# A change to a kernel

A Trainium2 kernel in raw Bass. Each change is traced through the code before it is run; then its result is given, and at the end why.

## The inputs

From the reference program:

~~~python
D_MODEL = 1024
BATCH = 1
SEQ = 1024
DEPTH = 1
N_META = 16
NORM_EPS = 1e-6
RWKV_HEADS = 16
RWKV_HEAD_DIM = 64
RWKV_WIDTH = RWKV_HEADS * RWKV_HEAD_DIM
DECAY_LORA = 64
AAA_LORA = 64
GATE_LORA = 128
RWKV_GN_EPS = 64e-5
RWKV_COLS = 3 * RWKV_WIDTH + DECAY_LORA + AAA_LORA + GATE_LORA
DIFF_HEADS = 8
DIFF_HEAD_DIM = 64
DIFF_V_DIM = 2 * DIFF_HEAD_DIM
DIFF_QK_WIDTH = DIFF_HEADS * 2 * DIFF_HEAD_DIM
DIFF_V_WIDTH = DIFF_HEADS * DIFF_V_DIM
DIFF_COLS = 2 * DIFF_QK_WIDTH + DIFF_V_WIDTH
ROPE_THETA = 500000.0
ROPE_DIM = DIFF_HEAD_DIM // 4
Q_BLOCK = 128
GATE_COLS = 2 * D_MODEL
IN_COLS = RWKV_COLS + DIFF_COLS + GATE_COLS
N_GROUPS = 4
EXPERTS_PER_GROUP = 8
N_EXPERTS = N_GROUPS * EXPERTS_PER_GROUP
TOP_K = 2
EXPERT_FF = 512
MOE_BLOCK = 128
kernel_name = 'hybrid_rwkv7_diffattn_hmoe'
~~~

The reference program's inputs, by name, type and shape:

~~~text
x: float32 [1, 1024, 1024]
meta_tokens: float32 [16, 1024]
norm1_w: float32 [1, 1024]
w_in: float32 [1, 1024, 8448]
rwkv_mu: float32 [1, 3328]
rwkv_w0: float32 [1, 1024]
rwkv_w2: float32 [1, 64, 1024]
rwkv_a0: float32 [1, 1024]
rwkv_a2: float32 [1, 64, 1024]
rwkv_g2: float32 [1, 128, 1024]
rwkv_k_k: float32 [1, 1024]
rwkv_k_a: float32 [1, 1024]
rwkv_r_k: float32 [1, 16, 64]
rwkv_ln_w: float32 [1, 1024]
rwkv_ln_b: float32 [1, 1024]
q_norm_w: float32 [1, 64]
k_norm_w: float32 [1, 64]
lambda_q1: float32 [1, 64]
lambda_k1: float32 [1, 64]
lambda_q2: float32 [1, 64]
lambda_k2: float32 [1, 64]
diff_subln_w: float32 [1, 128]
w_branch_rwkv: float32 [1, 1024, 1024]
w_branch_diff: float32 [1, 1024, 1024]
w_out: float32 [1, 1024, 1024]
norm2_w: float32 [1, 1024]
router_group_w: float32 [1, 1024, 4]
router_group_b: float32 [1, 4]
router_expert_w: float32 [1, 1024, 32]
router_expert_b: float32 [1, 32]
expert_w_gate: float32 [1, 32, 1024, 512]
expert_w_up: float32 [1, 32, 1024, 512]
expert_w_down: float32 [1, 32, 512, 1024]
~~~

## The kernel

This version passes the check below. Parts that the changes do not touch are left out, as marked.

~~~python
import math
from contextlib import ExitStack
import numpy as np
import concourse.bass as bass
from concourse import mybir
F32 = mybir.dt.float32
F32R = mybir.dt.float32r
I32 = mybir.dt.int32
U32 = mybir.dt.uint32
ALU = mybir.AluOpType
ACT = mybir.ActivationFunctionType
AX = mybir.AxisListType
META, SEQ, D = 16, 1024, 1024
T = META + SEQ
TT = 104
NT = T // TT
# ... lines 17 to 26 left out
ROPE, THETA = DD // 4, 500000.0
OPEN = 16
# ... lines 29 to 33 left out
    def __init__(self, eng, sem, start=0):
        self.eng, self.sem, self.n = eng, sem, start
# ... lines 36 to 40 left out
    def sb(name, shape, dt=F32):
        return st.enter_context(nc.sbuf_tensor(name, shape, dt))
# ... lines 43 to 45 left out
    def sem(name, first=OPEN):
        sems.append((nc.alloc_semaphore(name), first))
        return sems[-1][0]
# ... lines 49 to 56 left out
def constants(nc, c):
    with ExitStack() as st:
        sb, ps, sem, begin = scope(nc, st)
        zeroed = sem("ident_zeroed")
        block = begin()
        @block.gpsimd
        def _(pool):
            nc.gpsimd.memset(c.eps[:], EPS).then_inc(zeroed, 1)
            nc.gpsimd.memset(c.ident[:], 0.0).then_inc(zeroed, 1)
            pool.wait_ge(zeroed, 2 + OPEN)
            nc.gpsimd.affine_select(out=c.ident[:], in_=c.ident[:], compare_op=ALU.not_equal, fill=1.0,
                                    base=0, pattern=[[-1, 128]], channel_multiplier=1).then_inc(zeroed, 1)
            pool.wait_ge(zeroed, 3 + OPEN)
def norm1(nc, c):
    with ExitStack() as st:
        sb, ps, sem, begin = scope(nc, st)
# ... lines 73 to 94 left out
        def _(sp):
# ... lines 96 to 99 left out
            with sp.Fori(1, NT // 2) as i:
                for s in range(2):
                    sp.wait_ge(h_used, 2 * i + s - 1 + OPEN)
                    sp.dma_start(h[:, s, :], c.x[0, bass.ds((2 * i + s) * TT - META, TT), :]).then_inc(h_in[s], 16)
        @block.scalar
        def _(act):
            with act.Fori(0, NT // 2) as i:
                for s in range(2):
                    act.wait_ge(h_in[s], 16 * i + (32 if s == 0 else 16) + OPEN)
                    nc.scalar.activation(sq[:], h[:, s, :], ACT.Square,
                                         accum_out=ms[:, s:s + 1]).then_inc(sq_done, 1)
                    act.wait_ge(sq_done, 2 * i + s + 1 + OPEN)
                    nc.scalar.activation(rs[:, s:s + 1], ms[:, s:s + 1], ACT.Sqrt, bias=c.eps[0:TT, :],
                                         scale=1.0 / D).then_inc(rs_done, 1)
                    act.wait_ge(scaled, 4 * i + 2 * s + 2 + OPEN)
                    nc.scalar.copy(c.uH[:, :, bass.ds((2 * i + s) * TT, TT)], v[:, s]).then_inc(high, 1)
        @block.vector
        def _(dve):
            dve.wait_ge(w_in, 16 + OPEN)
            with dve.Fori(0, NT // 2) as i:
                for s in range(2):
# ... lines 121 to 133 left out
                    here = bass.ds((2 * i + s) * TT, TT)
# ... lines 135 to 137 left out
        def _(pe):
            with pe.Fori(0, NT // 2) as i:
                for s in range(2):
                    pe.wait_ge(u_done, 2 * i + s + 1 + OPEN)
                    pe.wait_ge(scaled, 4 * i + OPEN)
                    for k in range(KD):
                        last = nc.tensor.transpose(pt[:, s, k // 4, (k % 4) * TT:(k % 4 + 1) * TT],
                                                   u[:, s, k::KD], c.ident[0:TT, 0:TT])
                    last.then_inc(t_done, 1)
def project_features(nc, c):
    with ExitStack() as st:
        sb, ps, sem, begin = scope(nc, st)
# ... lines 150 to 161 left out
        zeroed = sem("pf_zeroed")
# ... lines 163 to 167 left out
        def _(pool):
            nc.gpsimd.memset(zero[:], 0.0).then_inc(zeroed, 1)
        @block.sync
        def _(sp):
            for s in range(2):
                sp.dma_start(w[:, s], w_v[:, :, s * 128:s * 128 + 128]).then_inc(w_ready[s], 16)
            sp.wait_ge(zeroed, 1 + OPEN)
            with sp.Fori(NE, NBLK) as n:
                sp.dma_start(c.yD[bass.ds(n * SLOTS, SLOTS), :], zero[:]).then_inc(cleared, 16)
            for lo, hi, shift in ((1, RI, 0), (RI, RI + GI, GATE_COL - RWKV_COLS)):
                with sp.Fori(lo, hi) as i:
                    for s in range(2):
                        sp.wait_ge(low[s], i + OPEN)
                        sp.dma_start(w[:, s], w_v[:, :, bass.ds((2 * i + s) * 128 + shift, 128)]).then_inc(w_ready[s], 16)
# ... lines 182 to 201 left out
        def split_high(act, s, i):
            act.wait_ge(w_ready[s], 16 * i + 16 + OPEN)
            act.wait_ge(product[s], i + OPEN)
            nc.scalar.copy(wH[:, s], w[:, s]).then_inc(high[s], 1)
# ... lines 206 to 209 left out
        def _(act):
            split_high(act, 0, 0)
            split_high(act, 1, 0)
            with act.Fori(0, RI + GI) as i:
                read_out(act, 0, i)
                nc.scalar.copy(ev[:, 0, :].rearrange("p (n t) -> p n t", n=NCOL),
                               acc[:, 0, :, 0:CW]).then_inc(copied[0], 1)
                for s in range(2):
                    act.wait_ge(copied[s], i + 1 + OPEN)
                    split_high(act, s, i + 1)
                    act.dma_start(c.pT[bass.ds(2 * i + s, 1)].rearrange("o p t -> (o p) t"),
# ... lines 221 to 233 left out
def project_heads(nc, c):
    NB = 2 * D // 512
    G = 512 // DD
    with ExitStack() as st:
        sb, ps, sem, begin = scope(nc, st)
# ... lines 239 to 254 left out
        tp = ps("ph_tp", [128, 2, 512])
# ... lines 256 to 268 left out
        turned = sem("ph_turned")
# ... lines 270 to 275 left out
        U = 2 * NT
# ... lines 277 to 279 left out
        def _(sp):
# ... lines 281 to 284 left out
            with sp.Fori(0, NB + 2) as i:
                sp.wait_ge(low, i + OPEN)
                sp.dma_start(w[:], w_v[:, :, bass.ds(i * 512 + DIFF_COL, 512)]).then_inc(w_ready, 16)
# ... lines 288 to 293 left out
        def split_high(act, b, blk):
            act.wait_ge(w_ready, 16 * blk + 16 + OPEN)
            nc.scalar.copy(wH[:, b], w[:]).then_inc(high, 1)
# ... lines 297 to 300 left out
        def _(pe):
            def turn(i, u):
                pe.wait_ge(roped, U * i + u + 1 + OPEN)
                pe.wait_ge(staged, (U * i + u) // 1 - 1 + OPEN) if u >= 2 else pe.wait_ge(staged, U * i + OPEN)
                for k in range(4):
                    last = nc.tensor.transpose(tp[:, u % 2, k * TT:(k + 1) * TT],
                                               qn[:, u % 2, k * 128:(k + 1) * 128], c.ident[0:TT, 0:TT])
                last.then_inc(turned, 1)
            with pe.Fori(0, NI) as i:
                for u in range(U):
                    b, t = divmod(u, NT)
# ... lines 312 to 315 left out
                    if u >= 1:
                        turn(i, u - 1)
                turn(i, U - 1)
            pe.wait_ge(normed, QK + OPEN)
            for u in range(U):
                b, t = divmod(u, NT)
# ... lines 322 to 327 left out
        def _(act):
            def stage(i, u):
                b, t = divmod(u, NT)
                act.wait_ge(turned, U * i + u + 1 + OPEN)
                if t == 0:
                    act.wait_ge(stored[b], 16 * i + OPEN)
                nc.scalar.copy(stg[:, b, :, t * TT:(t + 1) * TT],
                               tp[:, u % 2, 0:4 * TT].rearrange("p (k t) -> p k t", k=4)).then_inc(staged, 1)
                if t == NT - 1:
                    act.wait_ge(staged, U * i + u + 1 + OPEN)
                    act.dma_start(c.qkT[bass.ds(8 * i + 4 * b, 4)].rearrange("k p t -> p k t"),
# ... lines 339 to 341 left out
            with act.Fori(0, NI) as i:
                for u in range(U):
# ... lines 344 to 349 left out
                    nc.scalar.activation(rs[:, s, :], ms[:, s, :], ACT.Sqrt, bias=c.eps[0:TT, :],
# ... lines 351 to 356 left out
            for u in range(U):
                b, t = divmod(u, NT)
# ... lines 359 to 361 left out
                nc.scalar.copy(vst[:, u % 2, :], acc[:, u % 2, :]).then_inc(v_copied, 1)
# ... lines 363 to 367 left out
        def _(dve):
# ... lines 369 to 373 left out
            for part in range(2):
                with dve.Fori(part * (NI // 2), (part + 1) * (NI // 2)) as i:
                    ch = Chain(dve, vec, 2 * U * i)
                    for u in range(U):
# ... lines 378 to 383 left out
                        if u >= 2:
                            dve.wait_ge(turned, U * i + u - 1 + OPEN)
                        else:
                            dve.wait_ge(turned, U * i + OPEN)
# ... lines 388 to 395 left out
        def _(pool):
            pool.wait_ge(tables, 64 + OPEN)
            with pool.Fori(0, NI) as i:
                ch = Chain(pool, rope_step, 3 * U * i)
                for u in range(U):
                    b, t = divmod(u, NT)
                    pool.wait_ge(normed, U * i + u + 1 + OPEN)
                    q3 = qn[:, u % 2, :].rearrange("p (g d) -> p g d", g=G)
                    h = ROPE // 2
                    cs = cos[:, t, :].unsqueeze(1).to_broadcast([TT, G, ROPE])
                    sn = sin[:, t, :].unsqueeze(1).to_broadcast([TT, G, ROPE])
                    ch(nc.gpsimd.tensor_tensor(ra[:], q3[:, :, 0:ROPE], cs, ALU.mult))
                    ch(nc.gpsimd.tensor_tensor(rb[:, :, 0:h], q3[:, :, h:ROPE], sn[:, :, 0:h], ALU.mult))
                    ch(nc.gpsimd.tensor_tensor(rb[:, :, h:ROPE], q3[:, :, 0:h], sn[:, :, h:ROPE], ALU.mult))
                    nc.gpsimd.tensor_tensor(q3[:, :, 0:ROPE], ra[:], rb[:], ALU.add).then_inc(roped, 1)
                    pool.wait_ge(roped, U * i + u + 1 + OPEN)
# ... lines 412 to 418 stand in the diff
        lams = sb("at_lams", [TT, 4, DD])
        lj = sb("at_lj", [TT, 2, DD])
        ls = sb("at_ls", [TT, 2])
        le = sb("at_le", [TT, 2])
        nlam = sb("at_nlam", [TT, 1])
        nmx = sb("at_nmx", [TT, 2, 2])
# ... lines 425 to 431 stand in the diff
        osq = sb("at_osq", [TT, 128])
        S = [ps(f"at_S{n}", [TT, 1536]) for n in range(2)]
        tp = ps("at_tp", [TT, 512])
        pv = ps("at_pv", [TT, 512])
        tables = sem("at_tables")
        lam_sum = sem("at_lam_sum")
# ... lines 438 to 443 stand in the diff
        maxed = [sem(f"at_maxed{n}") for n in range(2)]
        exped = [sem(f"at_exped{n}") for n in range(2)]
        mixed = sem("at_mixed")
        turned = sem("at_turned")
        moved = sem("at_moved")
        pv_done = sem("at_pv_done")
        o_done = sem("at_o_done")
        squared = sem("at_squared")
# ... lines 452 to 454 left out
        U = 2 * NT
        GR = [-(-(t + 1) // 4) for t in range(NT)]
        BEFORE = [sum(GR[u2 % NT] for u2 in range(u)) for u in range(U + 1)]
        NG = BEFORE[U]
        @block.sync
        def _(sp):
            for j, src in enumerate((c.lambda_q1, c.lambda_k1, c.lambda_q2, c.lambda_k2)):
                sp.dma_start(lams[:, j, :], src.to_broadcast([TT, DD])).then_inc(tables, 16)
# ... lines 463 to 469 stand in the diff
        def _(pool):
            nc.gpsimd.memset(mask[:], 0.0).then_inc(mask_made, 1)
# ... lines 472 to 521 stand in the diff
            for j in range(2):
                nc.vector.tensor_tensor_reduce(out=lj[:, j, :], in0=lams[:, 2 * j, :], in1=lams[:, 2 * j + 1, :],
                                               scale=1.0, scalar=0.0, op0=ALU.mult, op1=ALU.add,
                                               accum_out=ls[:, j:j + 1]).then_inc(lam_sum, 1)
            dve.wait_ge(lam_exp, 1 + OPEN)
            LAMBDA0 = 0.8 - 0.6
            ch = Chain(dve, vec)
            ch(nc.vector.tensor_tensor(nlam[:], le[:, 1:2], le[:, 0:1], ALU.subtract))
            ch(nc.vector.tensor_scalar(nlam[:], nlam[:], -LAMBDA0, None, ALU.add))
            dve.wait_ge(mask_made, 2 + OPEN)
            def maxima(i, u, ch):
                t = u % NT
                for n in range(2):
                    dve.wait_ge(scored[n], U * i + u + 1 + OPEN)
                    ch(nc.vector.tensor_tensor(S[n][:, t * TT:(t + 1) * TT], S[n][:, t * TT:(t + 1) * TT],
                                               mask[:], ALU.add))
                    nc.vector.tensor_reduce(nmx[:, u % 2, n:n + 1], S[n][:, 0:(t + 1) * TT], AX.X, ALU.max,
                                            negate=True).then_inc(maxed[n], 1)
            def mix(i, u, ch):
                t, s = u % NT, u % 2
                for n in range(2):
# ... lines 543 to 550 stand in the diff
                dve.wait_ge(pv_done, U * i + u + 1 + OPEN)
                dve.wait_ge(stored[s], 16 * (U // 2 * i + u // 2) + OPEN)
# ... lines 553 to 574 stand in the diff
                act.dma_start(c.oD[t, :, bass.ds((2 * i + u // NT) * 128, 128)], o[:, u % 2, :]).then_inc(stored[u % 2], 16)
# ... lines 576 to 594 stand in the diff
SUB = 13
DECAY = math.exp(-0.5)
GN_EPS = 64e-5
def rwkv(nc, c):
    with ExitStack() as st:
        sb, ps, sem, begin = scope(nc, st)
        x3 = sb("rw_x3", [128, 3, T + 1])
        d3 = sb("rw_d3", [128, 3, T])
        m2 = sb("rw_m2", [128, 2, T])
        v = sb("rw_v", [128, 2, T])
        lo = sb("rw_lo", [128, 2, T])
# ... lines 606 to 647 left out
        R = sb("rw_R", [TT, 128])
        Uu = sb("rw_U", [TT, 128])
        S = sb("rw_S", [128, 2, 128])
# ... lines 651 to 666 left out
        PIECES = ((0, 352), (352, 704), (704, T))
# ... lines 668 to 740 left out
        def _(sp):
# ... lines 742 to 753 left out
            def load(p, f):
                sp.wait_ge(prep_dve, len(DV) * p + OPEN)
                for j in range(3):
                    sp.dma_start(x3[:, j, 1:T + 1], c.pT[bass.ds(f + 8 * j, 1)].rearrange("o p t -> (o p) t")).then_inc(x_in, 16)
                fs = bass.ds(f * 128, 128)
# ... lines 759 to 763 left out
            def store(n):
                sp.wait_ge(gn_dve, 8 * n + 8 + OPEN)
                sp.dma_start(c.yrT[bass.ds(n, 1)].rearrange("o p t -> (o p) t"), yw[:]).then_inc(y_out, 16)
# ... lines 767 to 774 left out
            load(NF, 0)
            store(NF - 1)
            sp.wait_ge(g2_in, 16 * (NF + 1) + OPEN)
            sp.wait_ge(y_out, 16 * NF + OPEN)
        mm, tr = nc.tensor.matmul, nc.tensor.transpose
        half = lambda h: slice(64 * h, 64 * h + 64)
        chunk = lambda t: slice(t * TT, (t + 1) * TT)
        @block.tensor
# ... lines 783 to 789 stand in the diff
                dve_ge = lambda k: pe.wait_ge(sdve[ln], SD * (5 * p + t // 2) + k + OPEN)
                act_ge = lambda k: pe.wait_ge(sact[ln], SA * (5 * p + t // 2) + k + OPEN)
                if n == 1:
                    if ln == 1:
                        pe.wait_ge(sdve[0], SD * (5 * p + t // 2) + 1 + OPEN)
                    else:
                        pe.wait_ge(sdve[1], SD * (5 * p + t // 2 - 1) + 1 + OPEN) if t > 0 else pe.wait_ge(sdve[1], SD * 5 * p + OPEN)
                    if t == 0:
# ... lines 798 to 808 left out
                elif n == 3:
                    for j in range(2):
                        for h in range(2):
                            mm(bank[0:TT, bq, j * 128 + 64 * h:j * 128 + 64 * h + 64], bkz[:, z, h, j, chunk(t)],
                               c.ident[:, half(h)], start=True, stop=True)
                    last = tr(bank[0:TT, bq, 256:384], v[:, z, chunk(t)], c.ident[:])
# ... lines 815 to 837 left out
                elif n == 10:
                    dve_ge(6)
                    for h in range(2):
                        mm(at(bx, 0, h), Nn[:, ln, 1, h, :], Q[:, ln, 1, h, :], start=True, stop=True)
                        mm(at(bx, 1, h), Q[:, ln, 1, h, :], Nn[:, ln, 1, h, :], start=True, stop=True)
                        last = tr(at(bq, 0, h), Q[:, ln, 1, h, :], c.ident[0:TT, 0:TT])
# ... lines 844 to 861 left out
                elif n == 14:
                    dve_ge(10)
                    for h in range(2):
                        last = tr(at(bq, 0, h), G[:, ln, 1, h, :], c.ident[0:TT, 0:TT])
                last.then_inc(spe[ln], 1)
            def seq(p, z, t, q):
                C = NT * p + t
                m, ln = (NT * z + t) % 4, t % 2
                vv = lambda h: tok[:, m, 2, half(h)]
                o = lambda k, h=None: bank[0:TT, 6, 128 * k:128 * (k + 1)] if h is None else bank[0:TT, 6, 128 * k + 64 * h:128 * k + 64 * h + 64]
                if q == 1:
# ... lines 873 to 875 left out
                    pe.wait_ge(seq_act, 3 * C + OPEN)
                    for h in range(2):
                        last = mm(o(0, h), M4[:, m, h, 2, :], vv(h), start=(t == 0 or h == 0), stop=(t == 0), skip_group_check=t > 0)
                    if t > 0:
                        last = mm(o(0), kr[:, z, 0, chunk(t)], S[:, t % 2, :], start=False, stop=True, skip_group_check=True)
                elif q == 2:
                    pe.wait_ge(seq_act, 3 * C + 1 + OPEN)
                    for h in range(2):
                        last = mm(o(1, h), MT[:, m, h, :], R[:, half(h)], start=True, stop=True)
                elif q == 3:
                    pe.wait_ge(seq_act, 3 * C + 2 + OPEN)
# ... lines 887 to 890 left out
                else:
# ... lines 892 to 895 left out
                    for h in range(2):
                        mm(o(2, h), M4[:, m, h, 1, :], Uu[:, half(h)], start=(t == 0 or h == 0), stop=False, skip_group_check=t > 0)
                        last = mm(o(2, h), M4[:, m, h, 3, :], vv(h), start=False, stop=(t == 0), skip_group_check=t > 0)
                    if t > 0:
                        last = mm(o(2), kr[:, z, 1, chunk(t)], S[:, t % 2, :], start=False, stop=True, skip_group_check=True)
                last.then_inc(seq_pe, 1)
            def wide_piece(p, z, what):
# ... lines 903 to 911 left out
                lo_, hi = PIECES[j]
                out = bank[:, 7, 0:hi - lo_]
                if kind == "w":
                    pe.wait_ge(wa_in, 32 * p + 32 + OPEN)
                    last = mm(out, wa[0:64, :], lo[0:64, 0, lo_:hi], start=True, stop=True)
                elif kind == "a":
                    last = mm(out, wa[64:128, :], lo[64:128, 0, lo_:hi], start=True, stop=True)
                elif kind == "g":
                    pe.wait_ge(g2_in, 16 * p + 16 + OPEN)
                    last = mm(out, g2[:], lo[:, 1, lo_:hi], start=True, stop=True)
                elif kind == "ss":
                    pe.wait_ge(prep_act, ac(p, "kk2"))
                    last = mm(out, ones[:], kn[:, lo_:hi], start=True, stop=True)
                elif kind == "bs":
                    pe.wait_ge(prep_dve, dv(p, "rk"))
                    last = mm(out, ones[:], d3[:, 0, lo_:hi], start=True, stop=True)
                else:
                    pe.wait_ge(gn_dve, 8 * p + 6 + OPEN)
                    for t in range(4 * j, min(4 * j + 4, NT)):
                        last = tr(bank[:, 7, (t % 4) * TT:(t % 4 + 1) * TT],
                                  Yq[:, t // 5, 2 * (t % 5):2 * (t % 5) + 2, :].rearrange("p h d -> p (h d)"), c.ident[0:TT, 0:TT])
                last.then_inc(wide_done[k], 1)
            pe.wait_ge(consts, 13 * 16 + OPEN)
            tr(bank[:, 5, 0:NR], rows_[:], c.ident[0:NR, 0:NR]).then_inc(par_turned, 1)
# ... lines 936 to 942 left out
        def _(act):
            act.wait_ge(pre, 3 + OPEN)
            nc.scalar.activation(lo[0:64, 0, :], lo[0:64, 0, :], ACT.Tanh).then_inc(lora, 1)
            nc.scalar.activation(lo[:, 1, :], lo[:, 1, :], ACT.Sigmoid).then_inc(lora, 1)
            def solve(p, z, t, n):
# ... lines 948 to 955 left out
                if n in what:
                    act.wait_ge(spe[ln], PEN * (5 * p + t // 2) + PE_STEPS.index(n) + 1 + OPEN)
                    nc.scalar.copy(*what[n]).then_inc(sact[ln], 1)
            def seq(p, z, t, q):
                C = NT * p + t
# ... lines 961 to 964 left out
                elif q == 2:
                    act.wait_ge(seq_pe, k + 2 + OPEN)
                    nc.scalar.copy(Uu[:], bank[0:TT, 6, 128:256]).then_inc(seq_act, 1)
                elif q == 4:
                    act.wait_ge(seq_pe, k + (4 if t < NT - 1 else 3) + OPEN)
                    nc.scalar.copy(Y[:, z, 2 * t:2 * t + 2, :].rearrange("p h d -> p (h d)"),
                                   bank[0:TT, 6, 256:384]).then_inc(seq_act, 1)
            def wide_piece(p, z, what):
# ... lines 973 to 976 left out
                lo_, hi = PIECES[j]
                src = bank[:, 7, 0:hi - lo_]
                act.wait_ge(wide_done[k], 3 * p + j + 1 + OPEN)
                if kind in "wa":
# ... lines 981 to 983 left out
                    ins = nc.scalar.activation(dst[:, lo_:hi], src, ACT.Sigmoid, bias=pf[:, z, b:b + 1])
                elif kind == "g":
                    ins = nc.scalar.copy(g[:, lo_:hi], src)
                elif kind == "ss":
                    ins = nc.scalar.activation(kn[:, lo_:hi], src, ACT.Sqrt)
                else:
# ... lines 990 to 993 left out
                    ins = nc.scalar.activation(yw[:, 4 * j * TT:4 * j * TT + n], bank[:, 7, 0:n], ACT.Identity,
                                               scale=pf[:, z, LN_W:LN_W + 1], bias=pf[:, z, LN_B:LN_B + 1])
                ins.then_inc(wide_read[k], 1)
            def prep(p, z, name):
# ... lines 998 to 1001 left out
                elif name == "P":
                    act.wait_ge(prep_dve, dv(p, "lpr"))
                    nc.scalar.activation(P[:], run[:], ACT.Exp, scale=-DECAY).then_inc(prep_act, 1)
                elif name == "Pp":
                    if not isinstance(p, int):
                        act.wait_ge(y_out, 16 * (p - 1) + OPEN)
                    nc.scalar.activation(Pp[:], sw[:], ACT.Exp, scale=-DECAY).then_inc(prep_act, 1)
                elif name == "Pi":
                    act.wait_ge(prep_dve, dv(p, "kkn"))
                    nc.scalar.activation(Pi[:], run[:], ACT.Exp, scale=DECAY).then_inc(prep_act, 1)
            def gn(p, z, k):
# ... lines 1013 to 1017 left out
                elif k == "norm":
                    act.wait_ge(gn_dve, 8 * p + 4 + OPEN)
                    nc.scalar.activation(gs[:, 2, :], gs[:, 1, :], ACT.Sqrt, bias=geps[0:TT, :], scale=1.0 / RD).then_inc(gn_act, 1)
# ... lines 1021 to 1025 left out
        def _(pool):
            tt = nc.gpsimd.tensor_tensor
            for z in range(2):
                for h in range(2):
                    nc.gpsimd.memset(bkz[half(1 - h), z, h], 0.0).then_inc(made_pool, 1)
            pool.wait_ge(made_pool, 4 + OPEN)
            def prep(p, z, name):
# ... lines 1033 to 1036 left out
                else:
# ... lines 1038 to 1044 left out
                    tt(bkz[half(h), z, h, "bk".index(name[0]), :], src[half(h)], Pi[half(h)], ALU.mult).then_inc(prep_pool, 1)
# ... lines 1046 to 1049 left out
        def _(dve):
# ... lines 1051 to 1056 left out
            for h in range(2):
                nc.vector.memset(ones[half(h), half(h)], 1.0).then_inc(made, 1)
# ... lines 1059 to 1067 left out
            for j in range(2):
                stt(out=lo[:, j, :], in0=d3[:, j, :], scalar=lmu[:, j:j + 1], in1=x3[:, j, 1:T + 1],
                    op0=ALU.mult, op1=ALU.add).then_inc(pre, 1)
            dve.wait_ge(pre, 3 + OPEN)
            def solve(p, z, t, n):
# ... lines 1073 to 1088 left out
                elif n == 6:
                    own(1)
                    tt(Q[:, ln, 0], M4[:, m, :, 0, :], c.ident[0:TT, 0:TT].unsqueeze(1).to_broadcast([TT, 2, TT]),
# ... lines 1092 to 1103 left out
            def seq(p, z, t, q):
                if q == 3 and t < NT - 1:
# ... lines 1106 to 1110 left out
                    else:
                        dve.wait_ge(seq_dve, (NT - 1) * p + t + OPEN)
                        tt(St[:], bank[:, 6, 384:512], S[:, t % 2, :], ALU.add).then_inc(seq_add, 1)
                    dve.wait_ge(seq_add, (NT - 1) * p + t + 1 + OPEN)
                    stt(out=S[:, (t + 1) % 2, :], in0=St[:], scalar=end, in1=ones[:], op0=ALU.mult,
                        op1=ALU.mult).then_inc(seq_dve, 1)
            def wide_piece(p, z, what):
                kind, j = what
                if kind == "bs":
                    k = KINDS.index(kind)
                    lo_, hi = PIECES[j]
                    dve.wait_ge(wide_done[k], 3 * p + j + 1 + OPEN)
                    tt(bon[:, lo_:hi], bank[:, 7, 0:hi - lo_], v[:, z, lo_:hi], ALU.mult).then_inc(wide_read[k], 1)
            def prep(p, z, name):
                q = lambda n: pf[:, z, n:n + 1]
                w = lambda *names: [dve.wait_ge(prep_dve, dv(p, x)) for x in names]
                if name == "pf":
                    ins = nc.vector.tensor_copy(pf[:, z], par[:, :, bass.ds(p, 1)].rearrange("p n o -> p (n o)"))
# ... lines 1129 to 1155 left out
                elif name[:3] == "rec":
                    t = int(name[3:])
                    w("kmax")
                    part = slice(t * T // RC, (t + 1) * T // RC)
# ... lines 1160 to 1212 left out
NG, EG = 4, 8
NE = NG * EG
# ... lines 1215 to 1219 left out
def merge_branches(nc, c):
    with ExitStack() as st:
        sb, ps, sem, begin = scope(nc, st)
# ... lines 1223 to 1239 left out
        turned = sem("mb_turned")
        moved = sem("mb_moved")
# ... lines 1242 to 1248 left out
        def _(sp):
# ... lines 1250 to 1253 left out
            with sp.Fori(1, NT // 2) as i:
                for s in range(2):
                    sp.wait_ge(turned, 2 * i + s - 1 + OPEN)
                    sp.dma_start(o[:, s, :], c.oD[bass.ds(2 * i + s, 1)].rearrange("o p d -> (o p) d")).then_inc(o_in[s], 16)
            with sp.Fori(0, KD) as i:
                for s, src in enumerate((c.w_branch_rwkv, c.w_branch_diff)):
                    sp.wait_ge(product[s], i + OPEN)
                    sp.dma_start(w[:, s], src.rearrange("o (k p) f -> p (o k) f", p=128)[:, :, bass.ds(i * 128, 128)]).then_inc(w_in[s], 16)
                    sp.wait_ge(gated[s], i + OPEN)
                    sp.dma_start(gt[:, s, :], c.pT[bass.ds(i + RT + 8 * s, 1)].rearrange("o p t -> (o p) t")).then_inc(g_in[s], 16)
        @block.scalar
        def _(act):
            nc.scalar.activation(rs[:], c.o_ms[:].rearrange("p t h -> p (t h)"), ACT.Sqrt, bias=c.eps[0:TT, :],
                                 scale=1.0 / 128).then_inc(rs_done, 1)
            with act.Fori(0, NT) as i:
                act.wait_ge(turned, i + 1 + OPEN)
                nc.scalar.copy(oT[:, :, bass.ds(i * TT, TT)].rearrange("p (b k) t -> p b k t", b=2),
                               bank[:, 0:2, 0:4 * TT].rearrange("p b (k t) -> p b k t", k=4)).then_inc(moved, 1)
# ... lines 1272 to 1302 left out
        def _(pe):
            with pe.Fori(0, NT // 2) as i:
                for s in range(2):
                    pe.wait_ge(vec, 4 * i + 2 * s + 4 + OPEN)
                    pe.wait_ge(moved, 2 * i + s + OPEN)
# ... lines 1308 to 1310 left out
                    last.then_inc(turned, 1)
            pe.wait_ge(moved, NT + OPEN)
# ... lines 1313 to 1322 left out
def output_and_route(nc, c):
    NR = NG + NE
    with ExitStack() as st:
        sb, ps, sem, begin = scope(nc, st)
# ... lines 1327 to 1341 left out
        squared = sem("or_squared")
# ... lines 1343 to 1345 left out
        turned = sem("or_turned")
        moved = sem("or_moved")
# ... lines 1348 to 1353 left out
        def _(sp):
# ... lines 1355 to 1358 left out
            sp.dma_start(wr[:, :, 0:NG], c.router_group_w.rearrange("o (k p) e -> p (o k) e", p=128)).then_inc(w_in, 16)
            sp.dma_start(wr[:, :, NG:NR], c.router_expert_w.rearrange("o (k p) e -> p (o k) e", p=128)).then_inc(w_in, 16)
# ... lines 1361 to 1375 left out
        def _(pe):
            def route(t):
                s = t % 2
                pe.wait_ge(normed, t + 1 + OPEN)
                if t >= 1:
                    pe.wait_ge(moved, t + OPEN)
# ... lines 1382 to 1384 left out
                last.then_inc(turned, 1)
                pe.wait_ge(moved, t + 1 + OPEN)
# ... lines 1387 to 1405 left out
        def _(dve):
            dve.wait_ge(w_in, 64 + OPEN)
            ch = Chain(dve, vec)
            for t in range(NT):
# ... lines 1410 to 1416 left out
                if t >= 2:
                    dve.wait_ge(turned, t - 1 + OPEN)
# ... lines 1419 to 1422 left out
        def _(act):
            def move(t):
                s = t % 2
                act.wait_ge(turned, t + 1 + OPEN)
                nc.scalar.copy(uT[:, s, :].rearrange("p (b n) -> p b n", b=2), bank[:, 4:6, 0:4 * TT]).then_inc(moved, 1)
                act.wait_ge(logits, t + 1 + OPEN)
                nc.scalar.copy(c.logits[:, t, :], bank[0:TT, 6, 0:NR]).then_inc(kept, 1)
            for t in range(NT):
                s = t % 2
                act.wait_ge(added, t + 1 + OPEN)
                nc.scalar.activation(sq[:], h[:, s, :], ACT.Square, accum_out=ms[:, s:s + 1]).then_inc(squared, 1)
                act.wait_ge(squared, t + 1 + OPEN)
# ... lines 1435 to 1439 left out
def dispatch(nc, c):
    with ExitStack() as st:
        sb, ps, sem, begin = scope(nc, st)
        bias = sb("di_bias", [TT, NG + NE])
# ... lines 1444 to 1475 left out
        def _(sp):
            sp.dma_start(bias[:, 0:NG], c.router_group_b.to_broadcast([TT, NG])).then_inc(b_in, 16)
            sp.dma_start(bias[:, NG:], c.router_expert_b.to_broadcast([TT, NE])).then_inc(b_in, 16)
# ... lines 1479 to 1506 left out
        def _(act):
            act.wait_ge(shifted, 1 + OPEN)
            nc.scalar.activation(ge[:], ge[:], ACT.Exp).then_inc(g_exp, 1)
            act.wait_ge(shifted, 2 + OPEN)
            nc.scalar.activation(sm[:, E2, :], sm[:, DF, :], ACT.Exp).then_inc(e2_exp, 1)
# ... lines 1512 to 1586 left out
def experts(nc, c):
    with ExitStack() as st:
        sb, ps, sem, begin = scope(nc, st)
# ... lines 1590 to 1605 left out
        gu_done, opened, silu, mixed = sem("ex_gu_done"), sem("ex_opened"), sem("ex_silu"), sem("ex_mixed")
# ... lines 1607 to 1637 left out
        def _(pool):
            def gather(s, n, times):
                pool.dma_start(idx[:, s:s + 1], c.slotD[bass.ds(n * SLOTS, SLOTS), :].bitcast(U32)).then_inc(idx_in[s], 16)
                pool.wait_ge(idx_in[s], 16 * times + 16)
                pool.sem_inc(asked, 1)
                pool.indirect_dma_start(x[:, s, :], None, c.u2D, bass.IndirectOffsetOnAxis(ap=idx[:, s:s + 1], axis=0)).then_inc(gathered[s], 16)
# ... lines 1644 to 1653 left out
        def turn_x(pe, s, n, times):
            pe.wait_ge(gathered[s], 16 * times + 16)
# ... lines 1656 to 1659 left out
        def gate_up(pe, s, n, times):
            pe.wait_ge(x_moved, n + 1 + OPEN)
            pe.wait_ge(wgu_in[s], 32 * times + 32 + OPEN)
            pe.wait_ge(mixed, n + OPEN)
# ... lines 1664 to 1668 left out
        def turn_h(pe, s, n, times):
            pe.wait_ge(mixed, n + 1 + OPEN)
# ... lines 1671 to 1673 left out
        def project(pe, s, n, times):
            pe.wait_ge(h_moved, n + 1 + OPEN)
            pe.wait_ge(wd_in[s], 16 * times + 16 + OPEN)
# ... lines 1677 to 1704 left out
        def move_x(act, s, n):
            act.wait_ge(x_turned, n + 1 + OPEN)
            nc.scalar.copy(xT[:, s].rearrange("p (b k) t -> p b (k t)", b=2), bank[:, 0:2, :]).then_inc(x_moved, 1)
# ... lines 1708 to 1710 left out
        def move_h(act, n):
            act.wait_ge(h_turned, n + 1 + OPEN)
            nc.scalar.copy(hT[:].rearrange("p k t -> p (k t)"), bank[:, 4, :]).then_inc(h_moved, 1)
        def move_y(eng, s, n, times, o):
            eng.wait_ge(down, n + 1 + OPEN)
            eng.wait_ge(y_out[s], 16 * times + OPEN)
            copy = nc.scalar.copy if o == 0 else nc.vector.tensor_copy
            copy(y[:, s, o * 512:(o + 1) * 512], bank[:, 5 + o, :]).then_inc(y_moved[o], 1)
        def store_y(act, s, n):
            for o in range(2):
                act.wait_ge(y_moved[o], n + 1 + OPEN)
            act.dma_start(c.yD[bass.ds(n * SLOTS, SLOTS), :], y[:, s, :]).then_inc(y_out[s], 16)
# ... lines 1723 to 1755 left out
        def mix(dve, n):
            dve.wait_ge(opened, n + 1 + OPEN)
            dve.wait_ge(h_turned, n + OPEN)
            nc.vector.tensor_tensor(hid[:], bank[:, 2, :], sg[:], ALU.mult).then_inc(silu, 1)
            dve.wait_ge(silu, n + 1 + OPEN)
            nc.vector.tensor_tensor(hid[:], bank[:, 3, :], hid[:], ALU.mult).then_inc(mixed, 1)
# ... lines 1762 to 1773 left out
def combine(nc, c):
    with ExitStack() as st:
        sb, ps, sem, begin = scope(nc, st)
# ... lines 1777 to 1780 left out
        half = sem("co_half")
# ... lines 1782 to 1791 left out
        def _(pool):
            for t in range(NT):
                if t >= 2:
                    pool.wait_ge(summed, t - 1 + OPEN)
                for j in range(2):
                    pool.indirect_dma_start(y[:, t % 2, j, :], None, c.yD,
                                            bass.IndirectOffsetOnAxis(ap=c.sidx[:, j, t:t + 1], axis=0)).then_inc(y_in[t % 2][j], 16)
        @block.vector
        def _(dve):
            for t in range(NT):
# ... lines 1802 to 1804 left out
                nc.vector.scalar_tensor_tensor(out=h[:, s, :], in0=y[:, s, 0, :], scalar=c.gate[:, 0, t:t + 1], in1=h[:, s, :],
                                               op0=ALU.mult, op1=ALU.add).then_inc(half, 1)
                dve.wait_ge(half, t + 1 + OPEN)
# ... lines 1808 to 1861 left out
    c.qkT = dram("s_qkT", [2 * DH, 128, T])
# ... lines 1863 to 1871 left out
        sb = lambda name, shape, dt=F32: st.enter_context(nc.sbuf_tensor(name, shape, dt))
        c.ident = sb("ident", [128, 128])
# ... lines 1874 to 1903 left out
def rope_tables():
    half = ROPE // 2
# ... lines 1906 to 1934 left out
~~~

## The check

Each version is built for the chip and then run in the instruction-level simulator with its race detector on. The run must end, and the outputs must be finite and agree with the reference within bounds. A version can fail by a data race, a semaphore race, a deadlock, NaN or inf, wrong values, a read of memory that it has not written, or a refusal by the build. The simulator fills memory that was never written with NaN and refuses most reads of bytes that still belong to an earlier tile.

## Change 1, to the kernel above

~~~diff
--- before.py
+++ after.py
@@ -412,7 +412,7 @@
 def attention(nc, c):
     with ExitStack() as st:
         sb, ps, sem, begin = scope(nc, st)
-        q = sb("at_q", [128, 2, T])
+        q = sb("at_q", [128, 2, 2, T])
         k = sb("at_k", [128, 2, T])
         v = sb("at_v", [TT, 2, NT, 128])
         mask = sb("at_mask", [TT, TT])
@@ -425,7 +425,7 @@
         den = sb("at_den", [TT, 2, 2])
         rden = sb("at_rden", [TT, 2, 2])
         rel = sb("at_rel", [TT, 2])
-        e = sb("at_e", [TT, 2, T])
+        e = sb("at_e", [TT, 2, 2, T])
         a = sb("at_a", [TT, 2, T])
         aT = sb("at_aT", [TT, 2, 4 * TT])
         o = sb("at_o", [TT, 2, 128])
@@ -438,6 +438,7 @@
         lam_exp = sem("at_lam_exp")
         vec = sem("at_vec")
         mask_made = sem("at_mask_made")
+        zeroed = sem("at_zeroed")
         loaded = [sem(f"at_loaded{s}") for s in range(2)]
         head_done = [sem(f"at_head_done{s}") for s in range(2)]
         scored = [sem(f"at_scored{n}") for n in range(2)]
@@ -463,7 +464,9 @@
             with sp.Fori(0, NI) as i:
                 for s in range(2):
                     sp.wait_ge(head_done[s], i + OPEN)
-                    sp.dma_start(q[:, s, :], c.qkT[bass.ds(2 * i + s, 1)].rearrange("o p t -> (o p) t")).then_inc(loaded[s], 16)
+                    for n in range(2):
+                        half = slice(64 * n, 64 * n + 64)
+                        sp.dma_start(q[half, s, n, :], c.qkT[bass.ds(2 * i + s, 1), half].rearrange("o p t -> (o p) t")).then_inc(loaded[s], 16)
                     sp.dma_start(k[:, s, :], c.qkT[bass.ds(2 * i + s + DH, 1)].rearrange("o p t -> (o p) t")).then_inc(loaded[s], 16)
                     sp.dma_start(v[:, s], c.vD[:, :, bass.ds((2 * i + s) * 128, 128)].rearrange("n p d -> p n d")).then_inc(loaded[s], 16)
         @block.gpsimd
@@ -472,50 +475,62 @@
             pool.wait_ge(mask_made, 1 + OPEN)
             nc.gpsimd.affine_select(out=mask[:], in_=mask[:], compare_op=ALU.is_ge, fill=-3.0e38,
                                     base=0, pattern=[[-1, TT]], channel_multiplier=1).then_inc(mask_made, 1)
+            pool.wait_ge(mask_made, 2 + OPEN)
+            for n in range(2):
+                nc.gpsimd.memset(q[64 - 64 * n:128 - 64 * n, :, n, :], 0.0).then_inc(zeroed, 1)
+                pool.wait_ge(zeroed, n + 1 + OPEN)
         @block.tensor
         def _(pe):
-            def scores(i, u):
+            def scores(i, u, n):
                 s, t = divmod(u, NT)
-                if t == 0:
-                    pe.wait_ge(loaded[s], 48 * i + 48 + OPEN)
-                for n in range(2):
-                    pe.wait_ge(exped[n], U * i + u + OPEN)
-                    keys = (t + 1) * TT
-                    for lo in range(0, keys, 512):
-                        hi = min(lo + 512, keys)
-                        last = nc.tensor.matmul(S[n][:, lo:hi], q[64 * n:64 * n + 64, s, t * TT:(t + 1) * TT],
-                                                k[64 * n:64 * n + 64, s, lo:hi], start=True, stop=True)
-                    last.then_inc(scored[n], 1)
+                if t == 0 and n == 0:
+                    pe.wait_ge(loaded[s], 64 * i + 64 + OPEN)
+                pe.wait_ge(exped[n], U * i + u + OPEN)
+                keys = (t + 1) * TT
+                for lo in range(0, keys, 512):
+                    hi = min(lo + 512, keys)
+                    last = nc.tensor.matmul(S[n][:, lo:hi], q[:, s, n, t * TT:(t + 1) * TT], k[:, s, lo:hi],
+                                            start=True, stop=True)
+                last.then_inc(scored[n], 1)
+            def turn(i, u, g):
+                t = u % NT
+                if g == 0:
+                    pe.wait_ge(mixed, U * i + u + 1 + OPEN)
+                pe.wait_ge(moved, NG * i + BEFORE[u] + g + OPEN)
+                for j in range(4 * g, min(4 * g + 4, t + 1)):
+                    last = nc.tensor.transpose(tp[:, (j % 4) * TT:(j % 4 + 1) * TT],
+                                               a[:, u % 2, j * TT:(j + 1) * TT], c.ident[0:TT, 0:TT])
+                last.then_inc(turned, 1)
+            def times(i, u, g):
+                s, t = divmod(u, NT)
+                pe.wait_ge(moved, NG * i + BEFORE[u] + g + 1 + OPEN)
+                if g == 0:
+                    pe.wait_ge(o_done, U * i + u + OPEN)
+                for j in range(4 * g, min(4 * g + 4, t + 1)):
+                    last = nc.tensor.matmul(pv[:, 0:128], aT[:, (BEFORE[u] + g) % 2, (j % 4) * TT:(j % 4 + 1) * TT],
+                                            v[:, s, j, :], start=(j == 0), stop=(j == t))
+                if g == GR[t] - 1:
+                    last.then_inc(pv_done, 1)
             def values(i, u):
                 s, t = divmod(u, NT)
-                pe.wait_ge(mixed, U * i + u + 1 + OPEN)
-                def turn(g):
-                    pe.wait_ge(moved, NG * i + BEFORE[u] + g + OPEN)
-                    for j in range(4 * g, min(4 * g + 4, t + 1)):
-                        last = nc.tensor.transpose(tp[:, (j % 4) * TT:(j % 4 + 1) * TT],
-                                                   a[:, u % 2, j * TT:(j + 1) * TT], c.ident[0:TT, 0:TT])
-                    last.then_inc(turned, 1)
-                def times(g):
-                    pe.wait_ge(moved, NG * i + BEFORE[u] + g + 1 + OPEN)
-                    if g == 0:
-                        pe.wait_ge(squared, U * i + u + OPEN)
-                    for j in range(4 * g, min(4 * g + 4, t + 1)):
-                        last = nc.tensor.matmul(pv[:, 0:128], aT[:, (BEFORE[u] + g) % 2, (j % 4) * TT:(j % 4 + 1) * TT],
-                                                v[:, s, j, :], start=(j == 0), stop=(j == t))
-                    if g == GR[t] - 1:
-                        last.then_inc(pv_done, 1)
-                for g in range(GR[t]):
-                    turn(g)
-                    times(g)
+                for g in range(1, GR[t] + 1):
+                    if g < GR[t]:
+                        turn(i, u, g)
+                    times(i, u, g - 1)
                 if t == NT - 1:
                     pe.wait_ge(pv_done, U * i + u + 1 + OPEN)
                     pe.sem_inc(head_done[s], 1)
+            pe.wait_ge(zeroed, 2 + OPEN)
             with pe.Fori(0, NI) as i:
-                for u in range(U):
-                    scores(i, u)
-                    if u >= 1:
-                        values(i, u - 1)
-                values(i, U - 1)
+                for u in range(U + 2):
+                    if u < U:
+                        scores(i, u, 0)
+                    if u >= 2:
+                        turn(i, u - 2, 0)
+                    if u < U:
+                        scores(i, u, 1)
+                    if u >= 2:
+                        values(i, u - 2)
         @block.vector
         def _(dve):
             dve.wait_ge(tables, 64 + OPEN)
@@ -543,8 +558,8 @@
                     dve.wait_ge(exped[n], U * i + u + 1 + OPEN)
                 ch(nc.vector.reciprocal(rden[:, s, :], den[:, s, :]))
                 ch(nc.vector.tensor_scalar(rel[:, s:s + 1], rden[:, s, 1:2], den[:, s, 0:1], nlam[:], ALU.mult, ALU.mult))
-                nc.vector.scalar_tensor_tensor(out=a[:, s, 0:(t + 1) * TT], in0=e[:, 1, 0:(t + 1) * TT],
-                                               scalar=rel[:, s:s + 1], in1=e[:, 0, 0:(t + 1) * TT],
+                nc.vector.scalar_tensor_tensor(out=a[:, s, 0:(t + 1) * TT], in0=e[:, s, 1, 0:(t + 1) * TT],
+                                               scalar=rel[:, s:s + 1], in1=e[:, s, 0, 0:(t + 1) * TT],
                                                op0=ALU.mult, op1=ALU.add).then_inc(mixed, 1)
             def outs(i, u):
                 s = u % 2
@@ -553,22 +568,27 @@
                 nc.vector.tensor_scalar(o[:, s, :], pv[:, 0:128], rden[:, s, 0:1], None, ALU.mult).then_inc(o_done, 1)
             with dve.Fori(0, NI) as i:
                 ch = Chain(dve, vec, 4 * U * i + 2)
-                for u in range(U):
-                    maxima(i, u, ch)
-                    if u >= 1:
-                        outs(i, u - 1)
-                    mix(i, u, ch)
-                outs(i, U - 1)
+                for u in range(U + 2):
+                    if u < U:
+                        maxima(i, u, ch)
+                    if 1 <= u <= U:
+                        mix(i, u - 1, ch)
+                    if u >= 2:
+                        outs(i, u - 2)
         @block.scalar
         def _(act):
             act.wait_ge(lam_sum, 2 + OPEN)
             nc.scalar.activation(le[:], ls[:], ACT.Exp).then_inc(lam_exp, 1)
-            def move(i, u):
-                t = u % NT
-                for g in range(GR[t]):
-                    n = min(4, t + 1 - 4 * g) * TT
-                    act.wait_ge(turned, NG * i + BEFORE[u] + g + 1 + OPEN)
-                    nc.scalar.copy(aT[:, (BEFORE[u] + g) % 2, 0:n], tp[:, 0:n]).then_inc(moved, 1)
+            def exps(i, u, n):
+                t, s = u % NT, u % 2
+                act.wait_ge(maxed[n], U * i + u + 1 + OPEN)
+                act.wait_ge(mixed, U * i + u - 1 + OPEN)
+                nc.scalar.activation(e[:, s, n, 0:(t + 1) * TT], S[n][:, 0:(t + 1) * TT], ACT.Exp,
+                                     bias=nmx[:, s, n:n + 1], accum_out=den[:, s, n:n + 1]).then_inc(exped[n], 1)
+            def move(i, u, g):
+                n = min(4, u % NT + 1 - 4 * g) * TT
+                act.wait_ge(turned, NG * i + BEFORE[u] + g + 1 + OPEN)
+                nc.scalar.copy(aT[:, (BEFORE[u] + g) % 2, 0:n], tp[:, 0:n]).then_inc(moved, 1)
             def square(i, u):
                 t = u % NT
                 act.wait_ge(o_done, U * i + u + 1 + OPEN)
@@ -576,19 +596,17 @@
                 nc.scalar.activation(osq[:], o[:, u % 2, :], ACT.Square,
                                      accum_out=c.o_ms[:, t, bass.ds(2 * i + u // NT, 1)]).then_inc(squared, 1)
             with act.Fori(0, NI) as i:
-                for u in range(U):
-                    t = u % NT
-                    for n in range(2):
-                        act.wait_ge(maxed[n], U * i + u + 1 + OPEN)
-                        act.wait_ge(mixed, U * i + u + OPEN)
-                        nc.scalar.activation(e[:, n, 0:(t + 1) * TT], S[n][:, 0:(t + 1) * TT], ACT.Exp,
-                                             bias=nmx[:, u % 2, n:n + 1],
-                                             accum_out=den[:, u % 2, n:n + 1]).then_inc(exped[n], 1)
-                    if u >= 1:
-                        move(i, u - 1)
-                        square(i, u - 1)
-                move(i, U - 1)
-                square(i, U - 1)
+                for u in range(U + 2):
+                    if u < U:
+                        exps(i, u, 0)
+                    if u >= 2:
+                        move(i, u - 2, 0)
+                    if u < U:
+                        exps(i, u, 1)
+                    if u >= 2:
+                        for g in range(1, GR[(u - 2) % NT]):
+                            move(i, u - 2, g)
+                        square(i, u - 2)
             act.wait_ge(squared, NI * U + OPEN)
             for s in range(2):
                 act.wait_ge(stored[s], 16 * NI * U // 2 + OPEN)
@@ -783,7 +801,6 @@
         def _(pe):
             last_wide = [None]
             def solve(p, z, t, n):
-                C = NT * p + t
                 ln, m = t % 2, (NT * z + t) % 4
                 bx, bq = 2 + 2 * ln, 3 + 2 * ln
                 at = lambda b, k, h: bank[0:TT, b, (2 * k + h) * TT:(2 * k + h + 1) * TT]
~~~

### Trace

1. The diff, hunk by hunk.
 - `at_q` becomes `[128, 2, 2, T]`, and `at_e` becomes `[TT, 2, 2, T]`.
 - `at_zeroed` is a new semaphore.
 - The SP loop loads q as two 64-partition DMAs per s.
 - Pool clears the other halves of q.
 - PE: `scores` is split per n and contracts 128 partitions. `turn` and `times` are hoisted, and `times` waits on `o_done` instead of `squared`. The loop is skewed by two.
 - DVE: `mix` reads `e[:, s, ...]`, one trip behind `maxima`; `outs` runs two behind.
 - ACT: `exps` waits `mixed` at u-1; `move` takes g and is skewed.
 - rwkv `solve`: the local `C` is dropped.

2. Is there space? T = 1040, so q and e each grow by 8320 bytes per partition. The printed tiles of this scope come to q 16640, k 8320, v 10240, e 16640, a 8320, aT 3328, and about 4 KiB of small ones, near 67 KiB. The tiles of `c` are partly unseen, so no full total can be formed, but the growth is 16 KiB. PSUM is unchanged: two S tiles of three banks, plus tp and pv, make eight.

3. Who writes each byte of q? For n=0 the DMA writes partitions 0:64 of `q[.., s, 0, :]`, and the memset `q[64 - 64 * n:128 - 64 * n, :, n, :]` writes 64:128. For n=1 the DMA writes 64:128 and the memset 0:64. These are disjoint, and together they cover all 128 partitions for both s. Later loads never touch the zeros. PE starts after `pe.wait_ge(zeroed, 2 + OPEN)`, which is both memsets. The zero half times finite k adds nothing, so the product is the old 64-row one. Operands both start at partition 0, N is at most 512, and each `lo:hi` piece starts on a bank boundary. Legal and equal.

4. Load counts: two q, one k and one v give 64 per s per trip. `64 * i + 64` matches. SP issues the next set only after `head_done[s]`, which PE raises after all four were consumed, so no later DMA can fill an earlier count. The source `c.qkT[bass.ds(2 * i + s, 1), half]` is `[1, 64, T]`, which fits the destination.

5. When is `head_done[0]` raised? It comes at loop u=11 from `values(i, 9)`. By then scores for u=0..9 are long issued, and `mixed` for u=9, which PE waited for, depends on their completion. PE waits `pv_done` at U*i+10, so v, k and q of s=0 are free. For s=1 it is u=21, after scores(19) and times(19). Both hold.

6. S banks: scores(i,u,n) waits `exped[n]` at U*i+u, so the exp of u-1 is finished, and that followed `maxed`. DVE touches S only after `scored[n]`. No two engines can share an S bank. Could `nmx[:, u%2, n]` be overwritten before exps(u-2) reads it? maxima(u) follows scored(u), which follows exped(u-1). It cannot.

7. e and den: exps(i,u,n) writes slot u%2, last read by mix(u-2). The wait is `mixed` at U*i+u-1, the count after mix(u-2). For i=0, u=0 it asks 15, already met. For i=1, u=0 it asks 19+16: mixes 0..18 finished, and slot 0 was last used by u=18. For u=1 it asks 20, so mix(19) is done. U is even, so slots alternate over the seam. `rel` and `rden` are computed before the increment on `mixed`.

8. a: mix(u) runs on DVE in trip u+1, and overwrites what PE transposed for u-2. outs(u-2) stands in DVE trip u, before it, and waits `pv_done` at U*i+u-1. That count needs every times of u-2, each behind a `moved` that followed its turn. Covered. `rden[:, s, 0:1]` is read by outs(u-2) before mix(u) rewrites the slot, in trip order.

9. tp and aT, at t=9 (GR=3). PE order is turn0, scores(u+2,1), turn1, times0, turn2, times1, times2. turn(g) waits for moves through g-1, so tp is never rewritten under ACT. move(2) writes the slot times0 reads; it waits turned(2), and turn2 comes after times0. The TensorE page of the Trainium skill states that matmuls complete in program order, so times0 is done. move(1)'s slot was last read by the previous u's times, ahead of turn0. At t=0 (GR=1) the loop has only g=1: no turn, times0, `pv_done`. ACT's `range(1, 1)` is empty too, matching.

10. pv: times(u,0) now waits `o_done` at U*i+u, the outs of u-1, which is the only reader of pv. outs reads only after `pv_done`. The accumulation from j=0 to j=t is alone in its bank; transposes go to tp. No mixing of groups.

11. What did the removed wait on `squared` protect besides pv? It kept outs(u) from overwriting `o[:, u%2]` while the Square activation of u-2 read it. The `stored` wait covers only the DMA, issued before that activation. Is another path left? outs(2) waits `pv_done` at 3, which needs times(2,0), which waits the `moved` of move(2,0). On ACT, square(0) is in trip 2 and square(1) in trip 3, while move(2,0) is in trip 4. Two exps lie between square(0) and trip 3's tail alone. The PSUM page calls the ScalarE queue strict FIFO, and increments on engine instructions fire at completion. So the read of `o` by square(0) lies well before the move that PE waits on. Over the seam: outs(i+1,0) needs move(i+1,0), which comes in trip 2 after squares 18 and 19 of iteration i. The ordering is through ACT's own order rather than through a direct wait, so this is the thinnest place.

12. Can the skew deadlock? PE trip u asks exped(u-1), mixed(u-2), moves of u-2 and outs(u-3). DVE trip u asks scored(u), exped(u-1), pv_done(u-2). ACT trip u asks maxed(u), mix(u-2), turned(u-2), o_done(u-2). Take u=2. scores(2,0) needs exped[0] of 1, from ACT trip 1. turn(0,0) needs mix(0), from DVE trip 1. exps(2,0) needs maxima(2,0) and mix(0). maxima(2,1) needs scores(2,1), which on PE follows turn(0,0) only. exps(2,1) then clears, moves feed times(0), then outs(0), then square(0). Nobody asks a thing of a later trip. Trips 20 and 21: DVE does mix(19) and outs(18), then outs(19); PE asks mixed(18), then 19. Every count is produced.

13. Chain counts: `4 * U * i + 2` and four chained ops per u still hold: maxima runs 20 times with two, mix 20 times with two. The two ops before the loop give the 2. The body of `Chain` is left out, but the order of calls does not change the total.

14. rwkv `C`: `ln, m` and the printed branches of `solve` do not use it, and `seq` defines its own. Some branches of `solve` are left out, so a use there cannot be excluded, and none is assumed.

15. Weighing: no fault was found in counts, coverage, slots or queue order. The riskiest new access is outs(u) writing `o[:, s, :]` after the `squared` wait was taken away. It is closed by `pe.wait_ge(moved, NG * i + BEFORE[u] + g + 1 + OPEN)`, since that move follows the square on ACT's FIFO. The remaining doubt is whether the race detector honours that order, and the unseen lines of `solve`. The forecast is a pass.

Verdict before the run: it passes the check (chance of passing: 86 in 100).

### Result

The version failed with a data race.

~~~text
RaceCondition: Single-core race (core 0)
WRITE(at_rden) without proper synchronization with prior op READ(at_rden) which is DVE instruction #443, but this WRITE is only synchronized with DVE instructions through #441.
Prior Instruction I-4362 : DVE TensorScalarPtr wait:S[at_stored1]>=R[DVE_tmp_4331] out=[dt.float32@at_o_set+128:[[256, 104], [1, 128]]] in=[dt.float32@at_pv_set:[[512, 104], [1, 128]], dt.float32@at_rden_set+2:[[4, 104], [1, 1]]] op0=AluOpType.mult reverse0=False op1=AluOpType.bypass reverse1=False apply_transpose=False is_tensor_scalar_addr=False is_scalar_tensor_tensor=False is_tensor_tensor_scan=False negate_second_output=False  update:S[at_o_done]++1
Current Instruction I-4365 : DVE Reciprocal wait:S[at_exped1]>=R[DVE_tmp_4335] out=[dt.float32@at_rden_set+2:[[4, 104], [1, 2]]] in=[dt.float32@at_den_set+2:[[4, 104], [1, 2]]]  update:S[at_vec]++1
~~~

## Trying a fix

The prior op, DVE #443, is the multiply of `outs`, which reads `rden[:, 1, 0:1]` and raises `at_o_done`. The current op is the reciprocal of `mix`, which rewrites that slot. In most trips `maxima` stands between them, and its chained `vec` waits cover the read. The skewed loop runs `outs(i, 17)` at the end of trip 19, and trip 20 has no `maxima`: `mix(i, 19)` follows at once. Its `exped` waits do not depend on `outs(i, 17)`. Completion is likely known only through #441, the last chained op of `mix(i, 18)`. The line `for u in range(U + 2):` with `if u < U:` set this off. The reciprocal must wait for `outs(i, u - 2)`, count `U * i + u - 1` of `o_done`; placed in `mix`, that covers both slots and every trip.

~~~diff
--- before.py
+++ after.py
@@ -557,4 +557,5 @@
                 for n in range(2):
                     dve.wait_ge(exped[n], U * i + u + 1 + OPEN)
+                dve.wait_ge(o_done, U * i + u - 1 + OPEN)
                 ch(nc.vector.reciprocal(rden[:, s, :], den[:, s, :]))
                 ch(nc.vector.tensor_scalar(rel[:, s:s + 1], rden[:, s, 1:2], den[:, s, 0:1], nlam[:], ALU.mult, ALU.mult))
~~~

`outs(i, u - 2)` stands in trip u and `mix(i, u)` in trip u+1, so the count is always produced and nothing can deadlock. At the first use it asks for 15, already met; over the seam it asks for the previous head's `outs` of the same slot. No space or chain count changes. Later DVE increments of `o_done` follow the wait. A hidden fault could remain around `o` after the removed `squared` wait, but its path through `moved` appears to hold. Chance of passing: 88 in 100.

The patched version passed the check.

The run confirms that one wait on `o_done` closes the reported race and that no second fault shows in the simulator; the patched version was not run on a chip. The patch cures the fault and keeps the whole change. It gives up only the freedom of `mix` to start before `outs` of two units earlier has finished. That `vec` waits cover the middle trips rests on the left-out body of `Chain`; the text before the run states it as a fact, but it is an inference.

## Why change 1 failed

The rule comes from the message: DVE issue order alone does not order a read before a later write; a wait or an explicit drain must cover the reader. Before the change, mix(u-1) and maxima(u) both lay between outs(u-2) and mix(u), so chained operations came between in every trip. The chip's case is unclear and was not run: the stale reads that the VectorE page of the Trainium skill measures come after a write, while here the write comes after the read.

The trace in hindsight. Step 8 went wrong. It closed the `rden` reuse with "before mix(u) rewrites the slot, in trip order". That took order on the DVE queue for completion, without looking for a wait.

The printed code shows what was missing. outs signals only `o_done`, and nothing in the failing `mix` waits on `o_done`. Writing out trips 19 and 20 by hand shows the two slot-1 users side by side.

Step 13 counted the chain only in total and did not ask which operations it leaves uncovered. Step 12 visited trips 20 and 21 only for missing counts. Step 15's claim of no fault in queue order falls with step 8. The place it called riskiest, the write of `o` after the `squared` wait was taken away, raised nothing in the patched version.

To carry over. When a raw loop is skewed and guards drop a stage in its last trips, write out the tail and find, for each slot reused on one Vector queue, a wait or an explicit drain that covers the last reader, since the separating operations may exist only in middle trips.
